# A change to a kernel

A Trainium2 kernel in raw Bass. Each change is traced through the code before it is run; then its result is given, and at the end why.

## The inputs

From the reference program:

~~~python
D_MODEL = 2048
BATCH = 1
SEQ = 256
DEPTH = 1
MIX_WIDTH = D_MODEL
RWKV_WIDTH = MIX_WIDTH // 2
RWKV_HEAD = 64
RWKV_HEADS = RWKV_WIDTH // RWKV_HEAD
DECAY_LORA = 64
AAA_LORA = 64
GATE_LORA = 160
RWKV_LN_EPS = 64e-5
ATT_WIDTH = MIX_WIDTH - RWKV_WIDTH
ATT_HEAD = 128
ATT_HEADS = ATT_WIDTH // ATT_HEAD
ATT_KV_HEADS = 2
IDX_HEADS = 16
IDX_HEAD = 64
TOPK_MAX = 256
Q_BLOCK = 128
ROPE_THETA = 500000.0
N_MEM = 256
CROSS_HEADS = 4
CROSS_HEAD = 128
D_FF = 4 * D_MODEL
NORM_EPS = 1e-5
RWKV_SPLITS = (RWKV_WIDTH, RWKV_WIDTH, RWKV_WIDTH, DECAY_LORA, AAA_LORA, GATE_LORA)
ATT_SPLITS = (ATT_WIDTH, ATT_KV_HEADS * ATT_HEAD, ATT_KV_HEADS * ATT_HEAD,
              IDX_HEADS * IDX_HEAD, IDX_HEAD, IDX_HEADS)
RWKV_COLS = sum(RWKV_SPLITS)
ATT_COLS = sum(ATT_SPLITS)
IN_COLS = RWKV_COLS + ATT_COLS
CHUNK = 64
N_META = 16
HEAD_DIM = 128
SB_HEADS = 8
FOX_HEADS = 8
SB_WIDTH = SB_HEADS * HEAD_DIM
FOX_WIDTH = FOX_HEADS * HEAD_DIM
MIX_WIDTH_2 = SB_WIDTH + FOX_WIDTH
def setup_inputs(seed=0):
    out = dict(first_inputs(seed))
    for name, value in second_inputs(seed + 1).items():
        if name != "x":
            out[name + "_2"] = value
    return out
def setup_inputs(seed=0):
    import zlib
    import numpy as np
    out = dict(_drawn_inputs(seed))
    spreads = {}
    factors = {'lnx_w': 3.428,
     'lnx_b': 3.432,
     'norm_cross': 7.908,
     'norm_mem': 5.568,
     'fox_q_gain_2': 5.643,
     'fox_k_gain_2': 6.148,
     'sb_out_gain_2': 8.11,
     'fox_out_gain_2': 13.262,
     'norm_ffn_2': 7.985}
    for name, (base, spread) in spreads.items():
        noise = np.random.default_rng([zlib.crc32(name.encode()), seed]).standard_normal(out[name].shape)
        drawn = base * np.exp(spread * noise) if base else spread * noise
        out[name] = jnp.asarray(drawn.astype(out[name].dtype))
    for name, factor in factors.items():
        out[name] = (out[name] * factor).astype(out[name].dtype)
    return out
~~~

## The kernel

This version passes the check below. Parts that the changes do not touch are left out, as marked.

~~~python
import numpy as np
import concourse.bass as bass
from concourse import mybir
from concourse.alu_op_type import AluOpType as ALU
from contextlib import ExitStack
FP32 = mybir.dt.float32
I32 = mybir.dt.int32
U32 = mybir.dt.uint32
FP32R = mybir.dt.float32r
ACT = mybir.ActivationFunctionType
AX = mybir.AxisListType.X
P = 128
D = 2048
SEQ = 256
TILES = SEQ // P
# ... lines 16 to 19 left out
R_W, R_HEAD = 1024, 64
R_HEADS = R_W // R_HEAD
# ... lines 22 to 43 left out
CHUNK = 512
# ... lines 45 to 86 left out
def build(nc, A, out):
    with ExitStack() as ctx:
# ... lines 89 to 98 left out
        with nc.sbuf_tensor("lasting", [P, BASE], FP32) as lasting, nc.sbuf_tensor("zone", [P, TOTAL - BASE], FP32) as zone_all:
            pass
        parts, place = {}, 0
        for name, off, n in (("w_hi", RING, PARTS * CHUNK), ("w_lo", RING + PARTS * CHUNK, PARTS * CHUNK),
# ... lines 103 to 105 left out
            if off > place:
                ctx.enter_context(nc.sbuf_tensor(f"space_{place}", [P, off - place], FP32))
            if n:
                parts[off] = ctx.enter_context(nc.sbuf_tensor(name, [P, n], FP32R))
            place = off + n
        ints = ctx.enter_context(nc.sbuf_tensor("ints", [P, 32], I32))
        acc = ctx.enter_context(nc.psum_tensor("acc", [P, 8, CHUNK], FP32))
        top = [0]
        def at(off, *shape):
            n = 1
            for s in shape:
                n *= s
            assert off + n <= TOTAL, (off, n)
            v = zone_all[:, off - BASE:off - BASE + n] if off >= BASE else lasting[:, off:off + n]
            assert off >= BASE or off + n <= BASE
            if len(shape) == 2:
                v = v.rearrange("p (a b) -> p a b", a=shape[0])
            if len(shape) == 3:
                v = v.rearrange("p (a b c) -> p a b c", a=shape[0], b=shape[1])
            return v
# ... lines 126 to 139 left out
        ident = take(P)
        tri = take(P)
        upper = take(P)
        upper16 = take(P)
        lower16 = take(P)
        lower_rest = take(P)
        halves = take(8)[:, 0:2]
# ... lines 147 to 150 left out
        small = take(552)
# ... lines 152 to 156 left out
        bank = lambda k: acc[:, k, :]
        ssum, var, rstd = small[:, 0:4], small[:, 4:8], small[:, 8:12]
        rmax, rsum, rinv = small[:, 12:20], small[:, 20:28], small[:, 28:36]
        invf = small[:, 36:52]
        posf = small[:, 52:54]
# ... lines 162 to 168 stand in the diff
        ang = small[:, 302:334].rearrange("p (t j) -> p t j", t=TILES)
        turns_i = ints[:, 0:32].rearrange("p (t j) -> p t j", t=TILES)
        zero_row = small[:, 334:335]
        yst = small[:, 424:488].rearrange("p (k t h) -> p k t h", k=2, t=TILES)
        kss = yst[:, 0]
        turn_tmp = small[:, 488:552].rearrange("p (k t j) -> p k t j", k=2, t=TILES)
# ... lines 175 to 186 left out
        key_t = at(z, TILES, R_W); z += TILES * R_W
        beta_t = at(z, TILES, R_W); z += TILES * R_W
        gate = at(z, TILES, R_W); z += TILES * R_W
        zs = z
        logd = at(z, R_W); z += R_W
        params = at(z, 4, R_W); z += 4 * R_W
        kk_sq = at(z, R_W)
        w0 = gate[:, 1]
# ... lines 195 to 207 stand in the diff
        qT = at(z, TILES, A_HEADS, P); z += SEQ * A_HEADS
        score = at(z, TILES, SEQ); z += TILES * SEQ
        left = at(z, SEQ); z += SEQ
# ... lines 211 to 214 left out
        cqT = at(Z + 2 * TILES * R_W, C_HEADS, SEQ)
        co = at(Z + 2 * TILES * R_W + C_HEADS * SEQ, TILES, C_W)
# ... lines 217 to 286 left out
        spots = [n * D for n in range(4)] + [base + (3 + n) * D for n in range(4)] + [X0 + n * D for n in range(4)]
# ... lines 288 to 347 left out
                     (64, 16, "norm_mix_2"), (80, 8, "sb_out_gain_2"), (88, 8, "fox_out_gain_2"), (96, 16, "norm_ffn_2"),
                     (112, 1, "fox_q_gain_2"), (113, 1, "fox_k_gain_2")]
        BIAS_ROW = 114
# ... lines 351 to 357 stand in the diff
            n = stage_no[name]
            inside = n if who == 0 else sum(s[who] for s in STAGES[:n])
            whole = len(STAGES) if who == 0 else sum(s[who] for s in STAGES)
            return (pair * whole + inside) * 2 + u + 1
        def g_wait(eng, pair, name, u, who):
# ... lines 363 to 371 stand in the diff
            else:
                with eng.Fori(0, n) as i:
                    body(i)
# ... lines 375 to 403 left out
        def _(sp):
            def stream(g):
                rows = g.w.rearrange("(s p) n -> p s n", p=P)
                def body(i):
                    for c in range(g.per_body):
                        width = g.widths[c]
                        for j in range(g.tiles):
# ... lines 411 to 413 left out
                            cols = bass.ds(i * (g.per_body * CHUNK) + g.col0 + c * CHUNK, width)
# ... lines 415 to 421 left out
            for row, rows, name in GAIN_ROWS:
                sp.dma_start(gain_rows[row:row + rows], A[name][0].rearrange("(s p) -> s p", p=P)).then_inc(s_gain, 16)
# ... lines 424 to 437 left out
        def _(pool):
# ... lines 439 to 446 left out
            def rests(*names):
                for name in names:
                    g = G[name]
                    def body(i):
                        for c in range(g.per_body):
                            width = g.widths[c]
                            for s in range(g.slabs):
                                slot, k = g.tile(i, c, s // SLOT_SLABS)[0], s % PARTS
                                pool.wait_ge(hi_ready, g.slab(i, c, s) + 1)
                                pool.tensor_tensor(w_lo[:, k, 0:width], ring[:, slot, s % SLOT_SLABS, 0:width],
                                                   w_hi[:, k, 0:width].bitcast(FP32), ALU.subtract).then_inc(lo_ready, 1)
# ... lines 458 to 469 left out
            step(pool.tensor_tensor(lower_rest, lower_rest, lower16, ALU.subtract))
            step(pool.memset(halves, 1.0))
            keep(halves, [[-64, 2]], 0, 1)
            keep(halves, [[64, 2]], 63, -1)
            for m, off in ((causal, 0), (strict, -1)):
                step(pool.memset(m, 0.0))
                for t in range(TILES):
# ... lines 477 to 482 stand in the diff
            def head_sums(dst, x, tmp):
                part, n = heads(tmp), R_HEAD // 2
                while n > 1:
                    step(TT(part[:, :, 0:n], x[:, :, 0:n], x[:, :, n:2 * n], ALU.add))
                    x, n = part, n // 2
                return TT(dst, part[:, :, 0], part[:, :, 1], ALU.add)
# ... lines 489 to 498 left out
            for t in range(TILES):
                for col, heads_n, width, half, stride in ((Q0, A_HEADS + A_KV, A_HEAD, 16, 1), (QI0, I_HEADS + 1, I_HEAD, 8, 2)):
# ... lines 501 to 508 left out
                    TT(x1, r[0], r[1], ALU.subtract)
                    step(TT(x2, r[2], r[3], ALU.add))
                step(pool.tensor_scalar(p[:, t, WI0:WI0 + I_HEADS], p[:, t, WI0:WI0 + I_HEADS], (I_HEADS * I_HEAD) ** -0.5, None, ALU.mult))
# ... lines 512 to 518 stand in the diff
                y = key_t[:, t]
                step(head_sums(yst[:, 0, t], heads(y), y_sq))
                step(pool.tensor_scalar(yst[:, 0, t], yst[:, 0, t], 1.0 / R_HEAD, None, ALU.mult))
# ... lines 522 to 524 left out
                pool.tensor_scalar(yst[:, 1, t], yst[:, 1, t], 1.0 / R_HEAD, 64e-5, ALU.mult, ALU.add).then_inc(s_yv, 1)
# ... lines 526 to 557 left out
        def _(act):
            step = Chain(act, s_act)
            def norm_start(name, src, rows=P, xn=xn):
                act.activation(xn[0:rows, 0], src(0), ACT.Square, accum_out=ssum[0:rows, 0:1]).then_inc(s_ss, 1)
            def norm_finish(name, src, rows=P, xn=xn):
                tiles = norm_tiles[name]
                act.wait_ge(s_var, norm_no[name] + 1)
                act.activation(rstd[0:rows, 0:tiles], var[0:rows, 0:tiles], ACT.Sqrt).then_inc(s_sd, 1)
                act.wait_ge(s_rstd, norm_no[name] + 1)
                if name != "final":
                    act.activation(xn[0:rows, 0], src(0), ACT.Copy, scale=var[0:rows, 0:1]).then_inc(s_xn, 1)
# ... lines 569 to 571 left out
            def hi(g, i, c, s, width=None):
                width = width or g.widths[min(c, len(g.widths) - 1)]
# ... lines 574 to 577 left out
                act.activation(w_hi[:, s % PARTS, 0:width], ring[:, slot, s % SLOT_SLABS, 0:width], ACT.Copy).then_inc(hi_ready, 1)
# ... lines 579 to 600 left out
            def round_turned(name, dst, gain, rows=P, tiles=TILES, slabs=SLABS, off=META, some=None):
                for t in some or range(tiles):
                    for k in range(slabs // 4):
# ... lines 604 to 606 left out
                        cols = slice(off + t * P, off + t * P + rows)
                        if gain is None:
                            act.activation(dst[:, 4 * k:4 * k + 4, cols], src, ACT.Copy).then_inc(s_xh, 1)
# ... lines 610 to 626 left out
            act.activation(small[:, 389:392], bank(0)[:, 112:115], ACT.Copy).then_inc(s_gains, 1)
# ... lines 628 to 678 left out
            for t in range(TILES):
# ... lines 680 to 682 left out
                act.activation(beta_t[:, t], beta_t[:, t], ACT.Sigmoid).then_inc(s_ae, 1)
                act.wait_ge(s_gd, t + 1)
                act.activation(gate[:, t], acc[:, 0:2].rearrange("p a b -> p (a b)"), ACT.Copy).then_inc(s_gate, 1)
                act.wait_ge(s_kss, t + 1)
                act.activation(kss[:, t], kss[:, t], ACT.Sqrt).then_inc(s_ksd, 1)
                act.wait_ge(s_cp, t + 1)
# ... lines 689 to 733 stand in the diff
            for t in range(TILES):
                act.wait_ge(s_qturn, t + 1)
                act.activation(qiT[:, t], acc[:, 2:4].rearrange("p a (j c) -> p (a j) c", c=P), ACT.Copy)
                act.activation(qT[:, t], acc[:, 4:6].rearrange("p a (j c) -> p (a j) c", c=P), ACT.Copy,
# ... lines 738 to 816 left out
            def reader_T(name, dsts, width, scale=1.0):
                g = G[name]
                def read(i, c):
                    chunk_done(act, g, c, i)
                    flat = dsts[c // 2].rearrange("p h c -> p (h c)")
                    for f in range(4):
                        at_, b = i * (8 * width) + (c % 2 * 4 + f) * width, 4 * (c % 2) + f
# ... lines 824 to 859 left out
            def stick_log(m):
                t, fox, hd = of(m)
# ... lines 862 to 869 left out
            def two_exps(m):
                t, fox, hd = of(m)
                pr = prob2[:, m % 3, 0:nk2(m)]
                if fox:
                    act.activation(pr, pr, ACT.Exp, bias=nmax[:, m % 3, 0:1], accum_out=psums[:, m % 4, 0:1]).then_inc(a_pr, 1)
                else:
                    act.activation(pr, stick[:, m % 3, 1, 0:nk2(m)], ACT.Exp).then_inc(a_pr, 1)
# ... lines 877 to 901 left out
            def read_scores(c):
                act.wait_ge(s_sp, c + 1)
                b = 4 * (c % 2)
                act.activation(scores[:, :, c * CHUNK:(c + 1) * CHUNK], acc[:, b:b + TILES], ACT.Copy).then_inc(s_sc, 1)
# ... lines 906 to 909 left out
            act.activation(coef[:, 0], coef[:, 0], ACT.Exp).then_inc(s_be, 1)
            for t in range(TILES):
# ... lines 912 to 914 left out
                for i in range(8):
# ... lines 916 to 923 left out
                    if t == 0 and i == 4:
                        act.wait_ge(s_bs, 2)
                        act.activation(coef[:, 1], coef[:, 1], ACT.Exp).then_inc(s_be, 1)
        @block.vector
        def _(dve):
            step = Chain(dve, s_vec)
            TT, TS, STT, RED = dve.tensor_tensor, dve.tensor_scalar, dve.scalar_tensor_tensor, dve.tensor_reduce
            def norm_scale(name, eps, rows=P, width=D, src=None, xn=xn, normed=None):
                tiles = norm_tiles[name]
                if src:
                    dve.drain()
                    dve.tensor_tensor_reduce(out=xn[:, 1], in0=src(1), in1=src(1), scale=1.0, scalar=0.0, op0=ALU.mult,
                                             op1=ALU.add, accum_out=ssum[:, 1:2]).then_inc(s_ss, 1)
                dve.wait_ge(s_ss, sums0[name] + tiles)
                TS(var[0:rows, 0:tiles], ssum[0:rows, 0:tiles], 1.0 / width, eps, ALU.mult, ALU.add).then_inc(s_var, 1)
                dve.wait_ge(s_sd, norm_no[name] + 1)
                dve.reciprocal(var[0:rows, 0:tiles], rstd[0:rows, 0:tiles]).then_inc(s_rstd, 1)
# ... lines 941 to 943 left out
            def rest_turned(name, dst, gain, rows=P, tiles=TILES, slabs=SLABS, off=META):
                for t in range(tiles):
                    for k in range(slabs // 4):
# ... lines 947 to 949 left out
                        cols = slice(off + t * P, off + t * P + rows)
# ... lines 951 to 988 left out
            for t in range(TILES):
                cur = p[:, t, 0:RWKV_COLS]
                step(TT(prev[:, t], prev[:, t], cur, ALU.subtract))
                step(TT(prev[:, t], prev[:, t], mu, ALU.mult))
                TT(cur, cur, prev[:, t], ALU.add).then_inc(s_mixed, 1)
# ... lines 994 to 1000 stand in the diff
                r_, k_ = p[:, t, 0:R_W], p[:, t, R_W:2 * R_W]
                a_, kk = beta_t[:, t], key_t[:, t]
# ... lines 1003 to 1005 left out
                TT(tmp, acc[:, 4:6].rearrange("p a b -> p (a b)"), w0, ALU.add).then_inc(s_zv, 1)
                dve.wait_ge(s_ad, t + 1)
                TT(a_, acc[:, 6:8].rearrange("p a b -> p (a b)"), params[:, 0], ALU.add).then_inc(s_av, 1)
                dve.wait_ge(s_ze, t + 1)
                dve.tensor_scalar_mul(logd, tmp, -E_HALF).then_inc(s_ld, 1)
# ... lines 1011 to 1021 left out
                step(TT(heads(kk), heads(kk), kss[:, t].unsqueeze(2).to_broadcast([P, R_HEADS, R_HEAD]), ALU.mult))
                step(TT(a_, a_, kk, ALU.mult))
                dve.wait_ge(s_cd, t + 1)
                TT(tmp, acc[:, 2:4].rearrange("p a b -> p (a b)"), logd, ALU.subtract).then_inc(s_cp, 1)
                dve.wait_ge(s_en, t + 1)
                STT(kk, kk, -1.0, tmp, ALU.mult, ALU.mult).then_inc(s_kd, 1)
                TT(a_, a_, logd, ALU.mult)
# ... lines 1029 to 1078 stand in the diff
                step(dve.tensor_copy(sc, causal[:, t, META:META + nk]))
                for i in range(I_HEADS // 2):
                    m = t * (I_HEADS // 2) + i
                    dve.wait_ge(s_rel, m + 1)
                    for j in range(2):
                        last = STT(sc, rel[:, m % 4, j, 0:nk], p[:, t, WI0 + 2 * i + j:WI0 + 2 * i + j + 1], sc,
                                   ALU.mult, ALU.add)
# ... lines 1086 to 1111 left out
            def finish_of(dst):
                def go(m):
                    step(dve.reciprocal(pinv[:, m % 4], psums[:, m % 4]))
                    TT(dst(m), bank(5 + m % 2)[:, 0:2 * P].rearrange("p (j d) -> p j d", j=2),
                       pinv[:, m % 4].unsqueeze(2).to_broadcast([P, 2, P]), ALU.mult).then_inc(a_done, 1)
# ... lines 1117 to 1128 left out
            def add_to_h(g, after={}):
                def body(i):
                    for c in range(g.per_body):
                        chunk_done(dve, g, c, i)
                        for t in range(TILES):
                            k = 2 * (c % 2) + t
                            cols = h[:, t, bass.ds(i * (g.per_body * CHUNK) + c * CHUNK, CHUNK)]
                            TT(cols, bank(k), cols, ALU.add).then_inc(acc_free[k], 1)
# ... lines 1137 to 1155 left out
            for half in range(2):
                g = G[f"up{half}"]
                def body(i):
                    for c in range(g.per_body):
# ... lines 1160 to 1167 left out
                        cols = bass.ds(i * (8 * SEQ) + c * (4 * SEQ), 4 * SEQ)
                        dve.tensor_copy(hid_hi[:, cols], square_now)
                        dve.drain()
                        TT(hid_lo[:, cols], square_now, hid_hi[:, cols].bitcast(FP32), ALU.subtract).then_inc(s_hid, 1)
# ... lines 1172 to 1210 left out
            def two_prepare(m):
                t, fox, hd = of(m)
# ... lines 1213 to 1223 left out
                TT(b, b, strict[:, t, 0:nk2(m)], ALU.add).then_inc(a_sm, 1)
            def two_finish(m):
                t, fox, hd = of(m)
                dst = merged[:, t, fox * W2 + hd * P:fox * W2 + (hd + 1) * P]
                src = bank(5 + m % 2)[:, 0:P]
                if fox:
                    step(dve.reciprocal(pinv[:, m % 4, 0:1], psums[:, m % 4, 0:1]))
                    TS(dst, src, pinv[:, m % 4, 0:1], None, ALU.mult).then_inc(a_done, 1)
                else:
                    dve.tensor_copy(dst, src).then_inc(a_done, 1)
# ... lines 1234 to 1266 left out
            def choose(t, c):
                hs, ks, js = slice(2 * c, 2 * c + 2), slice(4 * c, 4 * c + 4), slice(2 * c * E_TOP, 2 * (c + 1) * E_TOP)
                shape = [P, 2, E_TOP, E_TOP]
                rows = hot[:, js]
# ... lines 1271 to 1285 left out
                for q_ in range(2):
                    at_ = picked[:, 1 + q_, js].rearrange("p (h k) -> p h k", h=2).unsqueeze(3).to_broadcast(shape)
# ... lines 1288 to 1290 left out
                STT(experts[:, t, js], picked[:, 1, js], float(N_KEYS), picked[:, 2, js], ALU.mult, ALU.add).then_inc(s_ix0, 1)
# ... lines 1292 to 1337 left out
            for t in range(TILES):
                dve.wait_ge(rows_used[3], (2 * t + 1) * 8 + 9)
                for c in range(4):
                    cols = h[:, t, c * CHUNK:(c + 1) * CHUNK]
                    TT(cols, bank(4 * t + c), cols, ALU.add).then_inc(s_hb, 1)
        @block.tensor
        def _(pe):
# ... lines 1345 to 1347 left out
            def product(g, x, before={}):
                def body(i):
                    for c in range(g.per_body):
                        width = g.widths[c]
# ... lines 1352 to 1394 left out
            pe.transpose(bank(0)[:, 0:P], gain_rows, ident).then_inc(s_gt, 1)
# ... lines 1396 to 1417 left out
            for t in range(TILES):
# ... lines 1419 to 1421 left out
                for c in range(2):
                    cols = slice(c * CHUNK, (c + 1) * CHUNK)
                    last = pe.matmul(bank(4 + c), loraT[0:LORA_W, 0, tok], lora_up[0:LORA_W, 0, cols], start=True, stop=True)
                last.then_inc(s_zd, 1)
                for c in range(2):
                    cols = slice(c * CHUNK, (c + 1) * CHUNK)
# ... lines 1428 to 1431 left out
                for c in range(2):
                    cols = slice(c * CHUNK, (c + 1) * CHUNK)
                    pe.matmul(bank(c), loraT[:, 1, tok], lora_up[:, 1, cols], start=True, stop=False)
                    last = pe.matmul(bank(c), loraT[0:LORA_G - P, 2, tok], lora_up[0:LORA_G - P, 2, cols], start=False, stop=True)
                last.then_inc(s_gd, 1)
# ... lines 1437 to 1552 stand in the diff
                for k in range(A_KV):
                    last = pe.transpose(bank(1)[:, k * SEQ + t * P:k * SEQ + (t + 1) * P],
                                        p[:, t, K0 + k * P:K0 + (k + 1) * P], ident)
# ... lines 1556 to 1607 left out
            def dsa_scores(m):
                t, i = (m - M_DSA) // 4, (m - M_DSA) % 4
                nk = (t + 1) * P
                for j in range(2):
                    hd = 2 * i + j
# ... lines 1613 to 1709 left out
            def two_scores(m):
                t, fox, hd = of(m)
# ... lines 1712 to 1717 left out
            def two_values(m, j, n_):
                t, fox, hd = of(m)
                cols = slice(hd * P, (hd + 1) * P)
# ... lines 1721 to 1780 left out
~~~

## The check

Each version is built for the chip and then run in the instruction-level simulator with its race detector on. The run must end, and the outputs must be finite and agree with the reference within bounds. A version can fail by a data race, a semaphore race, a deadlock, NaN or inf, wrong values, a read of memory that it has not written, or a refusal by the build. The simulator fills memory that was never written with NaN and refuses most reads of bytes that still belong to an earlier tile.

## Change 1, to the kernel above

~~~diff
--- before.py
+++ after.py
@@ -162,7 +162,7 @@
         posi = ints[:, 0:2]
         m8 = small[:, 54:62]
         bonus = small[:, 78:110].rearrange("p (t h) -> p t h", t=TILES)
-        decayC = small[:, 110:174].rearrange("p (t h c) -> p t h c", t=TILES, h=R_HEADS)
+        decayC = small[:, 110:142].rearrange("p (t g c) -> p t g c", t=TILES, g=R_HEADS // 2)
         sincos = small[:, 174:238].rearrange("p (k t j) -> p k t j", k=2, t=TILES)
         rmean, rvar = small[:, 238:254], small[:, 254:270]
         turns_f = small[:, 270:302].rearrange("p (t j) -> p t j", t=TILES)
@@ -195,13 +195,15 @@
         lora_up = at(X0, 3, R_W)
         loraT = at(X0 + 3 * R_W, 3, SEQ)
         x_rest = X0 + 3 * R_W + 3 * SEQ
-        state = at(x_rest, R_W)
+        state = at(x_rest, R_HEADS // 2, R_HEAD)
         lnx = at(x_rest + R_W, 2, R_W)
         tmp = at(x_rest + 3 * R_W, R_W)
         n4 = 4 * P
         spots = [X0 + i * n4 for i in range(7)] + [x_rest + 3 * R_W + i * n4 for i in range(3)]
         spots += [zs + i * n4 for i in range(26 - len(spots))]
-        scr = [at(spot, 4, P) for spot in spots]
+        scr = [at(spot, n4) for spot in spots]
+        lower16c, lower_restc, upperc, upper16c = (m[:, 0:R_HEAD] for m in (lower16, lower_rest, upper, upper16))
+        tric, identc = upper[:, R_HEAD:P], upper16[:, R_HEAD:P]
         assert X0 + 7 * n4 <= x_rest and spots[9] + n4 <= X0 + 2 * XN
         z = Z + 3 * TILES * R_W
         qiT = at(z, TILES, I_HEADS // 2, P); z += SEQ * I_HEADS // 2
@@ -351,7 +353,7 @@
         gain_rows = at(TOTAL - P, P)
         STAGES = [("turned", 1, 1), ("pairs", 1, 0), ("square", 1, 1), ("fourth", 1, 1), ("eighth", 1, 1),
                   ("inverse", 1, 0), ("solve0", 1, 1), ("solve1", 1, 0), ("solve2", 1, 0), ("solve3", 1, 0),
-                  ("w_turned", 0, 1), ("sa0", 1, 0), ("state0", 1, 0), ("sa1", 1, 0), ("state1", 1, 0), ("y", 0, 1)]
+                  ("w_turned", 0, 1), ("sa0", 1, 0), ("state0", 1, 0), ("sa1", 1, 0), ("state1", 1, 0), ("y", 1, 0)]
         stage_no = {s[0]: n for n, s in enumerate(STAGES)}
         g_pe, g_ve, g_ac = sem("group_products"), sem("group_vector"), sem("group_scalar")
         def g_count(pair, name, u, who):
@@ -363,9 +365,18 @@
             if who == 0 or STAGES[stage_no[name]][who]:
                 eng.wait_ge((g_pe, g_ve, g_ac)[who], g_count(pair, name, u, who))
         PAIRS = [(t, q) for t in range(TILES) for q in (0, 2)]
-        (sAT, sBT, sKT, sRT, sD, sL, sDT, sAK, sRB, sRK, sX, sR, sY0) = range(13)
+        heads4 = lambda x: x.rearrange("p (j c) -> p j c", j=4)
+        pairs2 = lambda x: x.rearrange("p (h c) -> p h c", h=2)
         def S_(u, n):
-            return scr[u * 13 + n]
+            return scr[u * 10 + n]
+        def half_of(n, k, view):
+            return lambda u: view(S_(u, n)[:, k * 256:(k + 1) * 256])
+        gA, gB, gK, gR = (half_of(n, k, pairs2) for n in (0, 1) for k in range(2))
+        gD, gDT, gP, gPT = (half_of(n, k, heads4) for n in (2, 3) for k in range(2))
+        gX, gL, gAK, gRB = (half_of(n, k, heads4) for n in (4, 5) for k in range(2))
+        gRK, gSA = (half_of(6, k, heads4) for k in range(2))
+        gW = half_of(9, 0, pairs2)
+        gRight, gY0 = (lambda u, n=n: S_(u, n).rearrange("p (k j c) -> p k j c", k=2, j=4) for n in (7, 8))
         def loop(eng, n, body):
             if n == 1:
                 body(0)
@@ -477,6 +488,12 @@
                     keep(m[:, t, META:CTX], [[-1, SEQ]], t * P + off, 1, fill=NEG)
             pool.memset(zero_row, 0.0).then_inc(s_const, 1)
             step(pool.memset(eps_col, 1e-6))
+            for m in (upper, upper16, lower16, lower_rest):
+                step(pool.tensor_copy(m[R_HEAD:P, 0:R_HEAD], m[R_HEAD:P, R_HEAD:P]))
+            for m, full in ((tric, tri), (identc, ident)):
+                for c in range(2):
+                    rows = slice(c * R_HEAD, (c + 1) * R_HEAD)
+                    step(pool.tensor_copy(m[rows], full[rows, rows]))
             rests("in0", "cross_k", "cross_v", "in", "in_end")
             TT = pool.tensor_tensor
             heads = lambda x: x.rearrange("p (h n) -> p h n", n=R_HEAD)
@@ -512,7 +529,7 @@
                 pool.tensor_copy(keyI[:, t].rearrange("p (a d) -> p a d", a=2),
                                  p[:, t, KI0:KI0 + I_HEAD].unsqueeze(1).to_broadcast([P, 2, I_HEAD])).then_inc(s_rope, 1)
             for u in range(2):
-                g_wait(pool, len(PAIRS) - 1, "y", u, 2)
+                g_wait(pool, len(PAIRS) - 1, "y", u, 1)
             pool.wait_ge(s_lnx, 32)
             bc = lambda x: x.unsqueeze(2).to_broadcast([P, R_HEADS, R_HEAD])
             for t in range(TILES):
@@ -689,45 +706,33 @@
                 act.activation(tmp, tmp, ACT.Exp).then_inc(s_ea, 1)
                 c_all = acc[:, 2:4].rearrange("p a b -> p (a b)")
                 act.activation(logd, c_all, ACT.Exp, scale=-1.0).then_inc(s_en, 1)
-                act.activation(decayC[0:R_HEAD, t], bank(6)[0:R_HEAD, 0:2 * R_HEADS].rearrange("p (h c) -> p h c", c=2),
-                               ACT.Exp)
+                act.activation(decayC[:, t], bank(6)[:, 0:R_HEADS].rearrange("p (g c) -> p g c", c=2), ACT.Exp)
                 act.wait_ge(s_kd, t + 1)
                 act.activation(tmp, c_all, ACT.Exp).then_inc(s_ep, 1)
             for n, (t, q) in enumerate(PAIRS):
-                def copy(u, dst, b):
+                def copy(dst, b):
                     return act.activation(dst, b, ACT.Copy)
                 for u in range(2):
                     g_wait(act, n, "turned", u, 0)
-                    B = 4 * u
-                    copy(u, S_(u, sKT)[0:64], bank(B + 2)[0:64].rearrange("p (j c) -> p j c", j=4))
-                    copy(u, S_(u, sRT)[0:64], bank(B + 3)[0:64].rearrange("p (j c) -> p j c", j=4)).then_inc(g_ac, 1)
-                b4 = lambda k: bank(k).rearrange("p (j c) -> p j c", j=4)
-                for u in range(2):
-                    B = 4 * u
+                    copy(S_(u, 1), bank(4 * u + 3)).then_inc(g_ac, 1)
+                for u in range(2):
+                    cols = slice((q + u) * 256, (q + u) * 256 + 256)
+                    copy(S_(u, 7)[:, 0:256], key_t[:, t, cols])
                     g_wait(act, n, "square", u, 0)
-                    copy(u, S_(u, sKT), b4(B + 1))
-                    copy(u, S_(u, sBT), b4(B + 2))
-                    cols = slice((q + u) * 256, (q + u) * 256 + 256)
-                    copy(u, S_(u, sR)[:, :, 0:64], key_t[:, t, cols].rearrange("p (j c) -> p j c", j=4))
-                    copy(u, S_(u, sR)[:, :, 64:128], b4(B + 3)[:, :, 0:64]).then_inc(g_ac, 1)
-                for u in range(2):
-                    B = 4 * u
+                    copy(S_(u, 3), bank(4 * u))
+                    copy(S_(u, 7)[:, 256:512], bank(4 * u + 1)[:, 0:256]).then_inc(g_ac, 1)
+                for u in range(2):
                     g_wait(act, n, "fourth", u, 0)
-                    copy(u, S_(u, sD), b4(B + 1))
-                    copy(u, S_(u, sDT), b4(B + 2)).then_inc(g_ac, 1)
+                    copy(S_(u, 2), bank(4 * u + 1)).then_inc(g_ac, 1)
                 for u in range(2):
                     g_wait(act, n, "eighth", u, 0)
-                    copy(u, S_(u, sKT), b4(4 * u + 1)).then_inc(g_ac, 1)
+                    copy(gP(u), heads4(bank(4 * u + 1)[:, 0:256])).then_inc(g_ac, 1)
                 for u in range(2):
                     g_wait(act, n, "solve0", u, 0)
-                    copy(u, S_(u, sY0), b4(4 * u + 1)).then_inc(g_ac, 1)
+                    copy(S_(u, 8), bank(4 * u + 1)).then_inc(g_ac, 1)
                 for u in range(2):
                     g_wait(act, n, "w_turned", u, 0)
-                    copy(u, S_(u, sAT)[0:64], b4(4 * u)[0:64]).then_inc(g_ac, 1)
-                for u in range(2):
-                    g_wait(act, n, "y", u, 0)
-                    cols = slice((q + u) * 256, (q + u) * 256 + 256)
-                    copy(u, key_t[:, t, cols].rearrange("p (j c) -> p j c", j=4), b4(4 * u + 1)[:, :, 0:64]).then_inc(g_ac, 1)
+                    copy(gW(u), pairs2(bank(4 * u)[:, 0:256])).then_inc(g_ac, 1)
             act.wait_ge(s_kturn, 1)
             act.activation(kiT, bank(0)[:, 0:SEQ], ACT.Copy)
             act.activation(kT, bank(1).rearrange("p (k s) -> p k s", k=A_KV), ACT.Copy).then_inc(s_kT2, 1)
@@ -994,7 +999,7 @@
             dve.wait_ge(s_lt, 1)
             step(dve.tensor_copy(loraT[:, 0:2], acc[:, 4:6, 0:SEQ]))
             dve.tensor_copy(loraT[0:LORA_G - P, 2], bank(6)[0:LORA_G - P, 0:SEQ]).then_inc(s_lT, 1)
-            step(dve.memset(state[0:R_HEAD], 0.0))
+            step(dve.memset(state, 0.0))
             dve.wait_ge(s_par, 16 * 5)
             heads = lambda x: x.rearrange("p (h n) -> p h n", n=R_HEAD)
             for t in range(TILES):
@@ -1029,50 +1034,57 @@
                 TT(k_, k_, logd, ALU.mult)
                 dve.wait_ge(s_ep, t + 1)
                 TT(r_, r_, tmp, ALU.mult).then_inc(s_el, 1)
-            b4 = lambda k: bank(k).rearrange("p (j c) -> p j c", j=4)
-            m4 = lambda m: m.unsqueeze(1).to_broadcast([P, 4, P])
+            four = lambda x: x.rearrange("p (h e) c -> p e h c", e=2)
+            m4 = lambda m: m.unsqueeze(1).unsqueeze(1).to_broadcast([P, 2, 2, R_HEAD])
+            def pair_of(u, m):
+                return acc[:, 4 * u:4 * u + 2, m * P:(m + 1) * P].rearrange("p e (h c) -> p e h c", h=2)
             for n, (t, q) in enumerate(PAIRS):
                 for u in range(2):
-                    B = 4 * u
                     g_wait(dve, n, "turned", u, 0)
-                    dve.tensor_copy(S_(u, sAT)[0:64], b4(B)[0:64])
-                    dve.tensor_copy(S_(u, sBT)[0:64], b4(B + 1)[0:64]).then_inc(g_ve, 1)
-                for u in range(2):
-                    B = 4 * u
+                    dve.tensor_copy(S_(u, 0), bank(4 * u + 2)).then_inc(g_ve, 1)
+                for u in range(2):
                     g_wait(dve, n, "pairs", u, 0)
-                    TT(S_(u, sD), b4(B), m4(lower16), ALU.mult)
-                    TT(S_(u, sL), b4(B), m4(lower_rest), ALU.mult)
-                    step(TT(S_(u, sDT), b4(B + 1), m4(upper16), ALU.mult))
-                    TT(S_(u, sX), S_(u, sDT), m4(ident), ALU.add)
-                    TT(S_(u, sAK), b4(B + 2), m4(upper), ALU.mult)
-                    TT(S_(u, sRB), b4(B + 3), m4(tri), ALU.mult).then_inc(g_ve, 1)
+                    TT(four(gD(u)), pair_of(u, 0), m4(lower16c), ALU.mult)
+                    step(TT(four(gDT(u)), pair_of(u, 1), m4(upper16c), ALU.mult))
+                    TT(four(gL(u)), pair_of(u, 0), m4(lower_restc), ALU.mult)
+                    TT(four(gX(u)), four(gDT(u)), m4(identc), ALU.add)
+                    TT(four(gAK(u)), pair_of(u, 2), m4(upperc), ALU.mult)
+                    TT(four(gRB(u)), pair_of(u, 3), m4(tric), ALU.mult).then_inc(g_ve, 1)
                 for u in range(2):
                     g_wait(dve, n, "square", u, 0)
-                    TT(S_(u, sRK), b4(4 * u), m4(tri), ALU.mult).then_inc(g_ve, 1)
-                for name in ("fourth", "eighth", "inverse"):
+                    TT(four(gRK(u)), acc[:, 4 * u + 2:4 * u + 4, 0:P].rearrange("p e (h c) -> p e h c", h=2), m4(tric),
+                       ALU.mult).then_inc(g_ve, 1)
+                for name, b, k in (("fourth", 0, 0), ("eighth", 0, 0), ("inverse", 0, 0)):
                     for u in range(2):
                         g_wait(dve, n, name, u, 0)
-                        TT(S_(u, sX), b4(4 * u), S_(u, sX), ALU.add).then_inc(g_ve, 1)
+                        TT(gX(u), heads4(bank(4 * u)[:, 0:256]), gX(u), ALU.add).then_inc(g_ve, 1)
                 for u in range(2):
                     g_wait(dve, n, "solve0", u, 0)
-                    dve.tensor_copy(S_(u, sDT), b4(4 * u + 2)).then_inc(g_ve, 1)
+                    dve.tensor_copy(gDT(u), heads4(bank(4 * u + 2)[:, 0:256])).then_inc(g_ve, 1)
                 for name in ("solve1", "solve2", "solve3"):
                     for u in range(2):
                         g_wait(dve, n, name, u, 0)
                         g_wait(dve, n, "solve0", u, 2)
-                        TT(S_(u, sR), b4(4 * u + 3), S_(u, sY0), ALU.add).then_inc(g_ve, 1)
+                        TT(S_(u, 7), bank(4 * u + 3), S_(u, 8), ALU.add).then_inc(g_ve, 1)
                 for c in range(2):
                     rows = slice(64 * c, 64 * c + 64)
                     for u in range(2):
                         g_wait(dve, n, f"sa{c}", u, 0)
-                        TT(S_(u, sKT)[rows, :, 0:64], b4(4 * u + 2)[rows, :, 0:64], S_(u, sR)[rows, :, 64:128],
-                           ALU.add).then_inc(g_ve, 1)
+                        TT(four(gSA(u))[rows], acc[rows, 4 * u + 2:4 * u + 4, 0:P].rearrange("p e (h c) -> p e h c", h=2),
+                           four(gRight(u)[rows, 1]), ALU.add).then_inc(g_ve, 1)
                     for u in range(2):
                         g_wait(dve, n, f"state{c}", u, 0)
-                        st = state[0:64, (q + u) * 256:(q + u + 1) * 256].rearrange("p (j v) -> p j v", j=4)
-                        step(TT(st, st, b4(4 * u + 3)[0:64, :, 0:64], ALU.add))
-                        dec = decayC[0:64, t, 4 * (q + u):4 * (q + u) + 4, c:c + 1].to_broadcast([64, 4, 64])
-                        TT(st, st, dec, ALU.mult).then_inc(g_ve, 1)
+                        gs = slice(2 * (q + u), 2 * (q + u) + 2)
+                        st = state[:, gs]
+                        step(TT(st, st, pairs2(bank(4 * u)[:, 256:384]), ALU.add))
+                        TT(st, st, decayC[:, t, gs, c:c + 1].to_broadcast([P, 2, R_HEAD]), ALU.mult).then_inc(g_ve, 1)
+                for u in range(2):
+                    g_wait(dve, n, "y", u, 0)
+                    cols = slice((q + u) * 256, (q + u) * 256 + 256)
+                    y = key_t[:, t, cols].rearrange("p (h e c) -> p e h c", h=2, e=2)
+                    step(dve.tensor_copy(key_t[:, t, cols], bank(4 * u + 1)[:, 0:256]))
+                    TT(y, acc[:, 4 * u + 2:4 * u + 4, 256:384].rearrange("p e (h c) -> p e h c", h=2), y,
+                       ALU.add).then_inc(g_ve, 1)
             for t in range(TILES):
                 nk = (t + 1) * P
                 sc = score[:, t, 0:nk]
@@ -1437,116 +1449,131 @@
                 pe.wait_ge(s_ld, t + 1)
                 for c in range(2):
                     pe.matmul(bank(2 + c), tri, logd[:, c * CHUNK:(c + 1) * CHUNK], start=True, stop=True)
-                for hd in range(R_HEADS):
-                    last = pe.matmul(bank(6)[0:R_HEAD, 2 * hd:2 * hd + 2], logd[:, hd * R_HEAD:(hd + 1) * R_HEAD], halves,
-                                     start=hd == 0, stop=True, skip_group_check=True)
+                for g in range(R_HEADS // 2):
+                    last = pe.matmul(bank(6)[:, 2 * g:2 * g + 2], logd[:, g * P:(g + 1) * P], halves,
+                                     start=g == 0, stop=True, skip_group_check=True)
                 last.then_inc(s_cd, 1)
             pe.wait_ge(s_el, TILES)
+            chunks = [slice(64 * c, 64 * c + 64) for c in range(2)]
             for n, (t, q) in enumerate(PAIRS):
-                b4 = lambda k: bank(k).rearrange("p (j c) -> p j c", j=4)
-                V = lambda u, j: p[:, t, 2 * R_W + (q + u) * 256 + j * 64:2 * R_W + (q + u) * 256 + (j + 1) * 64]
-                K = lambda u, j: p[:, t, R_W + (q + u) * 256 + j * 64:R_W + (q + u) * 256 + (j + 1) * 64]
-                R = lambda u, j: p[:, t, (q + u) * 256 + j * 64:(q + u) * 256 + (j + 1) * 64]
-                AK_ = lambda u, j: key_t[:, t, (q + u) * 256 + j * 64:(q + u) * 256 + (j + 1) * 64]
-                BT_ = lambda u, j: beta_t[:, t, (q + u) * 256 + j * 64:(q + u) * 256 + (j + 1) * 64]
-                S0 = lambda u, j: state[0:64, (q + u) * 256 + j * 64:(q + u) * 256 + (j + 1) * 64]
-                def mm(b, j, lhsT, rhs, start=True, stop=True, rows=slice(0, P), width=P, check=False):
-                    return pe.matmul(b4(b)[rows, j, 0:width], lhsT, rhs, start=start, stop=stop, skip_group_check=check)
+                def own_cols(x, u, j):
+                    first = (q + u) * 256 + j * 64
+                    return x[:, t, first:first + 64]
+                V = lambda u, j: own_cols(p[:, :, 2 * R_W:3 * R_W], u, j)
+                K = lambda u, j: own_cols(p[:, :, R_W:2 * R_W], u, j)
+                B_ = lambda u, j: own_cols(beta_t, u, j)
+                def mm(out, lhsT, rhs, start=True, stop=True, check=False):
+                    return pe.matmul(out, lhsT, rhs, start=start, stop=stop, skip_group_check=check)
+                def by_chunk(b, j, lhsT, rhs, off=0, start=True, stop=True, check=False):
+                    for rows in chunks:
+                        last = mm(bank(b)[rows, off + j * 64:off + (j + 1) * 64], lhsT[rows, j], rhs[rows], start, stop, check)
+                    return last
+                def both_parts(b, j, lhsT, rhs):
+                    for rows in chunks:
+                        last = mm(bank(b)[rows].rearrange("p (k j c) -> p k j c", k=2, j=4)[:, :, j], lhsT[rows, j], rhs[rows, :, j])
+                    return last
+                def by_head(b, off, hp, left, right):
+                    for e in range(2):
+                        for rows in chunks:
+                            last = mm(bank(b + e)[rows, off + hp * 64:off + (hp + 1) * 64],
+                                      left[chunks[e], hp, rows], right[chunks[e], hp, rows])
+                    return last
                 def after(prev_stage, u):
                     g_wait(pe, n, prev_stage, u, 1)
                     g_wait(pe, n, prev_stage, u, 2)
                 for u in range(2):
                     if n:
                         g_wait(pe, n - 1, "state1", u, 1)
-                        g_wait(pe, n - 1, "y", u, 2)
-                    for b, src in enumerate((AK_, BT_, K, R)):
-                        for j in range(4):
-                            last = pe.transpose(b4(4 * u + b)[0:64, j], src(u, j), ident)
+                        g_wait(pe, n - 1, "y", u, 1)
+                    for b, src in enumerate((key_t, beta_t, p[:, :, R_W:2 * R_W], p[:, :, 0:R_W])):
+                        for hp in range(2):
+                            first = (q + u) * 256 + hp * P
+                            last = pe.transpose(bank(4 * u + 2 + b // 2)[:, (b % 2) * 256 + hp * P:(b % 2) * 256 + (hp + 1) * P],
+                                                src[:, t, first:first + P], ident)
                     last.then_inc(g_pe, 1)
                 for u in range(2):
                     after("turned", u)
-                    at_, bt, kt, rt = (S_(u, x) for x in (sAT, sBT, sKT, sRT))
+                    for hp in range(2):
+                        for m, (left, right) in enumerate(((gA, gB), (gB, gA), (gK, gA), (gB, gR))):
+                            last = by_head(4 * u, m * P, hp, left(u), right(u))
+                    last.then_inc(g_pe, 1)
+                for u in range(2):
+                    after("pairs", u)
+                    for hp in range(2):
+                        by_head(4 * u + 2, 0, hp, gK(u), gR(u))
                     for j in range(4):
-                        mm(4 * u, j, at_[0:64, j], bt[0:64, j])
-                        mm(4 * u + 1, j, bt[0:64, j], at_[0:64, j])
-                        mm(4 * u + 2, j, kt[0:64, j], at_[0:64, j])
-                        last = mm(4 * u + 3, j, bt[0:64, j], rt[0:64, j])
-                    last.then_inc(g_pe, 1)
-                for u in range(2):
-                    after("pairs", u)
-                    for j in range(4):
-                        mm(4 * u, j, S_(u, sKT)[0:64, j], S_(u, sRT)[0:64, j])
-                        mm(4 * u + 1, j, S_(u, sDT)[:, j], S_(u, sD)[:, j])
-                        mm(4 * u + 2, j, S_(u, sD)[:, j], S_(u, sDT)[:, j])
-                        last = mm(4 * u + 3, j, S_(u, sAK)[:, j], V(u, j), width=64)
+                        by_chunk(4 * u, j, gDT(u), gD(u)[:, j])
+                        by_chunk(4 * u, j, gD(u), gDT(u)[:, j], off=256)
+                        last = by_chunk(4 * u + 1, j, gAK(u), V(u, j))
                     last.then_inc(g_pe, 1)
                 for u in range(2):
                     after("square", u)
                     for j in range(4):
-                        mm(4 * u, j, S_(u, sKT)[:, j], S_(u, sX)[:, j])
-                        mm(4 * u + 1, j, S_(u, sBT)[:, j], S_(u, sKT)[:, j])
-                        last = mm(4 * u + 2, j, S_(u, sKT)[:, j], S_(u, sBT)[:, j])
+                        by_chunk(4 * u, j, gP(u), gX(u)[:, j])
+                        by_chunk(4 * u + 1, j, gPT(u), gP(u)[:, j])
+                        last = by_chunk(4 * u + 1, j, gP(u), gPT(u)[:, j], off=256)
                     last.then_inc(g_pe, 1)
                 for u in range(2):
                     after("fourth", u)
                     for j in range(4):
-                        mm(4 * u, j, S_(u, sD)[:, j], S_(u, sX)[:, j])
-                        last = mm(4 * u + 1, j, S_(u, sDT)[:, j], S_(u, sD)[:, j])
+                        by_chunk(4 * u, j, gD(u), gX(u)[:, j])
+                        last = by_chunk(4 * u + 1, j, gDT(u), gD(u)[:, j])
                     last.then_inc(g_pe, 1)
                 for u in range(2):
                     after("eighth", u)
                     for j in range(4):
-                        last = mm(4 * u, j, S_(u, sKT)[:, j], S_(u, sX)[:, j])
+                        last = by_chunk(4 * u, j, gP(u), gX(u)[:, j])
                     last.then_inc(g_pe, 1)
                 for u in range(2):
                     after("inverse", u)
                     for j in range(4):
-                        mm(4 * u + 1, j, S_(u, sX)[:, j], S_(u, sR)[:, j])
-                        last = mm(4 * u + 2, j, S_(u, sL)[:, j], S_(u, sX)[:, j])
+                        both_parts(4 * u + 1, j, gX(u), gRight(u))
+                        last = by_chunk(4 * u + 2, j, gL(u), gX(u)[:, j])
                     last.then_inc(g_pe, 1)
                 for a, b in (("solve0", "solve1"), ("solve1", "solve2"), ("solve2", "solve3")):
                     for u in range(2):
                         after(a, u)
-                        y = S_(u, sY0) if a == "solve0" else S_(u, sR)
+                        y = gY0(u) if a == "solve0" else gRight(u)
                         for j in range(4):
-                            last = mm(4 * u + 3, j, S_(u, sDT)[:, j], y[:, j])
+                            last = both_parts(4 * u + 3, j, gDT(u), y)
                         last.then_inc(g_pe, 1)
                 for u in range(2):
                     after("solve3", u)
-                    for j in range(4):
-                        last = pe.transpose(b4(4 * u)[0:64, j], S_(u, sR)[:, j, 0:64], ident)
+                    for hp in range(2):
+                        last = pe.transpose(bank(4 * u)[:, hp * P:(hp + 1) * P], S_(u, 7)[:, hp * P:(hp + 1) * P], ident)
                     last.then_inc(g_pe, 1)
-                for c in range(2):
-                    rows = slice(64 * c, 64 * c + 64)
+                for c, rows in enumerate(chunks):
                     for u in range(2):
                         if c == 0:
                             after("w_turned", u)
                             for j in range(4):
-                                mm(4 * u + 1, j, S_(u, sRK)[:, j], V(u, j), start=j == 0, stop=False, width=64, check=True)
+                                by_chunk(4 * u + 1, j, gRK(u), V(u, j), start=j == 0, stop=False, check=True)
                         else:
                             after("state0", u)
-                        for j in range(4):
-                            last = mm(4 * u + 2, j, S_(u, sAT)[0:64, j, rows], S0(u, j), rows=rows, width=64)
+                        for hp in range(2):
+                            for e in range(2):
+                                last = mm(bank(4 * u + 2 + e)[rows, hp * 64:(hp + 1) * 64], gW(u)[chunks[e], hp, rows],
+                                          state[chunks[e], 2 * (q + u) + hp])
                         last.then_inc(g_pe, 1)
                     for u in range(2):
-                        for j in range(4):
-                            mm(4 * u + 1, j, S_(u, sRT)[0:64, j, rows], S0(u, j), start=False, stop=False, rows=rows,
-                               width=64, check=True)
+                        for hp in range(2):
+                            for e in range(2):
+                                mm(bank(4 * u + 2 + e)[rows, 256 + hp * 64:256 + (hp + 1) * 64], gR(u)[chunks[e], hp, rows],
+                                   state[chunks[e], 2 * (q + u) + hp])
                         after(f"sa{c}", u)
                         for j in range(4):
-                            mm(4 * u + 3, j, BT_(u, j)[rows], S_(u, sKT)[rows, j, 0:64], start=True, stop=False,
-                               rows=slice(0, 64), width=64)
-                            last = mm(4 * u + 3, j, K(u, j)[rows], V(u, j)[rows], start=False, stop=True,
-                                      rows=slice(0, 64), width=64)
+                            hp, e = j // 2, j % 2
+                            new = bank(4 * u)[chunks[e], 256 + hp * 64:256 + (hp + 1) * 64]
+                            mm(new, B_(u, j)[rows], gSA(u)[rows, j], start=True, stop=False, check=True)
+                            last = mm(new, K(u, j)[rows], V(u, j)[rows], start=False, stop=True, check=True)
                         last.then_inc(g_pe, 1)
                 for u in range(2):
                     for j in range(4):
-                        last = mm(4 * u + 1, j, S_(u, sRB)[:, j], S_(u, sKT)[:, j, 0:64], start=False, stop=j == 3,
-                                  width=64, check=True)
+                        last = by_chunk(4 * u + 1, j, gRB(u), gSA(u)[:, j], start=False, stop=j == 3, check=True)
                     last.then_inc(g_pe, 1)
             for u in range(2):
                 g_wait(pe, len(PAIRS) - 1, "state1", u, 1)
-                g_wait(pe, len(PAIRS) - 1, "y", u, 2)
+                g_wait(pe, len(PAIRS) - 1, "y", u, 1)
             pe.wait_ge(s_rope, TILES)
             for t in range(TILES):
                 pe.transpose(bank(0)[:, t * P:(t + 1) * P], keyI[:, t], ident)
~~~

### Trace

1. The diff, hunk by hunk.
 - `decayC` shrinks to 32 columns, indexed by head pair `g`.
 - `state` becomes `[P, 8, 64]`. `scr` becomes flat 512-column tiles. `tric`/`identc` take columns 64:128 of `upper`/`upper16`.
 - In STAGES, `y` moves from scalar (who 2) to vector (who 1).
 - `S_` uses stride 10. The views gA to gY0 are halves of S0 to S9.
 - Pool copies mask blocks, and its `y` wait becomes who 1.
 - ACT: decay exp, and copies from banks 4u+3, 4u, 4u+1.
 - DVE: full `state` memset, pair arithmetic, new `y` add over banks 4u+1 to 4u+3.
 - PE: decay sums per pair, transposes per head pair, and the other products by chunk or by head, several with new bank assignments.

2. Views. `half_of(n, k, ...)` binds its arguments, and the lambda binds `n=n`. So gA, gB are S0 halves; gK, gR S1; gD, gDT S2; gP, gPT S3; gX, gL S4; gAK, gRB S5; gRK, gSA S6; Right S7; Y0 S8; W in S9. The highest index is 1*10+9 = 19 of 26 spots. In bounds.

3. Masks. Do consumers see the new pool copies, given that `s_const` is raised before them? Each copy sits in `step(...)`, and `rests("in0", ..., "in", ...)` follows on the same queue. Its subtraction raises `lo_ready`, which the projection products need before DVE can reach the recurrence. Copies stay within one partition range: rows 64:128 of columns 64:128 go to columns 0:64, then `tric` overwrites columns 64:128 of `upper`. The source block is read before it is overwritten. That ordering closes it as far as the printed lines go.

4. Counts. Vector now has 15 stages per pair, scalar 6 (turned, square, fourth, eighth, solve0, w_turned). DVE raises `g_ve` once per u in turned, pairs, square, fourth, eighth, inverse, solve0 to solve3, sa0, state0, sa1, state1, y: 15. ACT raises 6. The pool and PE tails ask for y with who 1. For n=0, y, u=1: (0+14)*2+1+1 = 30, which equals 15*2. Counts agree.

5. Decay. `logd[:, g*P:(g+1)*P]` as stationary gives 128 channel rows, and `bank(6)[:, 2g:2g+2]` fills 16 columns. ACT reads 0:16 as (8,2). start is set on g=0 only; later columns find clear bits and overwrite. Sound.

6. Turned and pairs. Transposes put A, B in bank 4u+2 and K, R in 4u+3; DVE copies the first and ACT the second, so the two readers use different banks. In pairs, `by_head` sends head e to bank 4u+e, so each bank receives one row tile at a time. `pair_of` reads `acc[:, 4u:4u+2, m*P...]` in (e, h) order, and `four(...)` reorders j=(h e) to match. The PE waits on the previous pair's state1 and y. It closes.

7. Square to solve3. In `by_chunk`, row tile c writes partitions of chunk c: two row tiles in one bank, but different quadrants, and the Trainium skill's PSUM page measures the collision per bank × quadrant. In square, ACT reads banks 4u and 4u+1, DVE 4u+2 and 4u+3; fourth waits on both through `after("square", u)`. In fourth, DVE reads bank 4u and ACT 4u+1; in solve0, ACT 4u+1 and DVE 4u+2. PE's solve1 writes 4u+3 after both waits. No overlap found here.

8. sa and state, c=0, u=0. PE writes `bank(4 * u + 2 + e)[rows, hp * 64:(hp + 1) * 64]`, that is banks 2 and 3, partitions 0:64, columns 0:128, then `last.then_inc(g_pe, 1)`. For u=1 it does the same in banks 6 and 7. The second u loop then starts with `mm(bank(4 * u + 2 + e)[rows, 256 + hp * 64:...], gR(u)[chunks[e], hp, rows], ...)`: banks 2 and 3, partitions 0:64, columns 256:384. Only after these four matmuls comes `after(f"sa{c}", u)`.

9. Who reads banks 2 and 3 meanwhile? DVE passes `g_wait(dve, n, "sa0", 0, 0)` on the first increment and runs `TT(four(gSA(u))[rows], acc[rows, 4 * u + 2:4 * u + 4, 0:P]..., four(gRight(u)[rows, 1]), ALU.add)`. That read covers banks 2 and 3 on partitions 0:64. Is there a wait between it and the R products? The only waits PE has after raising sa0 for u=0 are `after("w_turned", 1)`, met by ACT's copy and not by this DVE read. For u=1 there is nothing at all between raising sa0 and reaching its R products except u=0's `after("sa0", 0)`, which shows only that u=0's DVE read ended.

10. Are disjoint columns enough? No: the PSUM page says a TensorE write and a VectorE read in the same bank × quadrant collide even at disjoint columns, that nothing arbitrates, and that protection must go by bank × quadrant. Partitions 0:64 are quadrants 0 and 1 for both sides. In the removed lines the R products went to bank 4u+1 while DVE read 4u+2; the move to the sa banks is what creates the overlap.

11. Does timing make it occur? After DVE finishes sa0 for u=0 it goes directly to `g_wait(dve, n, "sa0", 1, 0)` and reads banks 6 and 7. PE, released by the u=0 increment, issues eight short state products for u=0 and then the R products of u=1 into banks 6 and 7. Eight 64-column products are a short time, comparable to the read with its fixed cost. For u=0, eight `by_chunk` products plus four sa products of u=1 lie between (for c=1 only four sa products). With c=1, rows 64:128 repeat the overlap in quadrants 2 and 3, over four pairs. An unordered pair exists on every trip whatever the exact times.

12. Remaining places. State: B_ and K accumulate in `bank(4u)[chunks[e], 256...]` with start, then stop, before the next group opens in that quadrant; DVE reads 256:384. In y, `gRK` starts at j=0 for both chunks and RB adds later in bank 4u+1 with no start between. DVE's y copies bank 4u+1 and adds banks 4u+2 and 4u+3; R columns were written for both chunks by then. Values look consistent, each DVE instruction takes one PSUM tensor, and its partitions match.

13. Forecast. The recurrence arithmetic traces correctly, and counts cannot hang. The R·state products written to banks 4u+2 and 4u+3 while DVE's sa read of those banks and quadrants is unordered should be met first, as a PSUM bank conflict reported by the race check.

Verdict before the run: it fails with a data race (chance of passing: 12 in 100).

### Result

The version failed with a data race.

~~~text
PsumBankConflict: PSUM bank conflict (core 0): DVE READ(acc) and the earlier PE WRITE(acc) both use PSUM bank 2, partitions 0-31, and nothing orders them: the earlier instruction is PE instruction #1898 and engine DVE is only synchronized with PE instructions through #1883.
Prior Instruction I-14739 :  PE Matmult out=[dt.float32@acc_set+1344:[[4096, 64], [1, 64]]] in=[dt.float32@lasting_set+18720:[[23520, 64], [1, 64]], dt.float32@lasting_set+15712:[[23520, 64], [1, 64]]] start_tensor_calc=True stop_tensor_calc=True tile_size=(64, 64) tile_position=(0, 0) 
Current Instruction I-10008 : DVE TensorTensor wait:S[group_products]>=23 out=[dt.float32@lasting_set+18144:[[23520, 64], [64, 2], [128, 2], [1, 64]]] in=[dt.float32@acc_set+1024:[[4096, 64], [512, 2], [1, 128]], dt.float32@lasting_set+21984:[[23520, 64], [64, 2], [128, 2], [1, 64]]] op=AluOpType.add  update:S[group_vector]++1
~~~

## Trying a fix

Steps 8 to 10 found it: DVE's u=0 `sa0` read (`group_products` >= 23, acc+1024) meets PE's R product at acc+1344, bank 2 column 320, PE #1898 against #1883. The `gR` products must follow `after(f"sa{c}", u)`, for both u and both c.

~~~diff
--- before.py
+++ after.py
@@ -1557,9 +1557,9 @@
                         last.then_inc(g_pe, 1)
                     for u in range(2):
+                        after(f"sa{c}", u)
                         for hp in range(2):
                             for e in range(2):
                                 mm(bank(4 * u + 2 + e)[rows, 256 + hp * 64:256 + (hp + 1) * 64], gR(u)[chunks[e], hp, rows],
                                    state[chunks[e], 2 * (q + u) + hp])
-                        after(f"sa{c}", u)
                         for j in range(4):
                             hp, e = j // 2, j % 2
~~~

The wait now ends DVE's sa read before PE writes those banks again. The R products still precede the `state{c}` increment, so they read the old state, and `y` reads their columns later. No count or space changes. Every other printed reader of a recurrence bank is waited for before PE reuses it. The stages after sa0 have not yet run, so a hidden conflict or a wrong value there remains the main risk. Chance of passing: 82 in 100.

The patched version passed the check.

The run confirms that the moved wait closes the conflict for both `u` and both `c`, with finite outputs within bounds; it was not run on a chip. The patch cures the fault and gives up the overlap of the R products with DVE's sa read. "The stages after sa0 have not yet run" is not quite true: PE had reached the R products, which belong to `state0`. No other printed place needs mending.

## Why change 1 failed

The Trainium skill's PSUM page decides the case: a TensorE write and a VectorE read of one bank and quadrant must be ordered, even at disjoint columns. Before the change the R products went to bank 4u+1 while DVE read 4u+2. On a chip the page has such an overlap raise PSUM_COLLISION and corrupt reads. Whether these two accesses meet in time was not run.

The trace in hindsight. The forecast was right. Steps 8 to 10 decided it, and they hold.

Step 1 is loose in calling all the views halves: `gRight` and `gY0` take the whole of S7 and S8. Step 11's durations are a guess, and the message needs only the missing order. Step 3 rests on left-out lines for how the projection products use `lo_ready`.

The patched version, which differs only in the moved wait, settles in the simulator the doubts of steps 3 to 7 and 12 about masks, counts, banks and values.

To carry over. When a change moves a matmul's output into a PSUM bank that another engine also reads or writes, check that waits order the two accesses, one way or the other, wherever they share a bank and a quadrant, whatever their columns.
